# A change to a kernel

A Trainium2 kernel in raw Bass. Each change is traced through the code before it is run; then its result is given, and at the end why.

## The inputs

From the reference program:

~~~python
D_MODEL = 1024
BATCH = 1
SEQ = 1024
DEPTH = 1
DEC_BATCH = 8
DEC_SEQ = 1
PAST_LEN = 8192
PAGE_SIZE = 128
MIX_WIDTH = D_MODEL
A_WIDTH = 3 * MIX_WIDTH // 8
A_HEADS = 4
A_HEAD_DIM = A_WIDTH // A_HEADS
CHUNK = 128
B_WIDTH = 3 * MIX_WIDTH // 8
B_BLOCKS = 8
B_BLOCK_DIM = B_WIDTH // B_BLOCKS
CONV_WIDTH = 4
LRU_C = 8.0
C_WIDTH = MIX_WIDTH - A_WIDTH - B_WIDTH
C_HEADS = 4
C_HEAD_DIM = C_WIDTH // C_HEADS
N_MEM = 256
IN_WIDTH = 3 * A_WIDTH + 2 * B_WIDTH + 2 * C_WIDTH
EPS = 1e-6
kernel_name = "hymba_gmlp_rglru_memxattn_step"
_drawn_inputs = setup_inputs
def setup_inputs(seed: int = 0) -> dict:
    key = jax.random.key(seed)
    ks = jax.random.split(key, 32)
    f32 = jnp.float32
    nrm = lambda k, s, sc: jax.random.normal(k, s, f32) * sc
    a_init = jax.random.uniform(ks[20], (DEPTH, B_WIDTH), f32, 0.9, 0.999)
    return {
        "x_prompt": nrm(ks[0], (BATCH, SEQ, D_MODEL), 1.0),
        "x_sample": nrm(ks[1], (DEC_BATCH, DEC_SEQ, D_MODEL), 1.0),
        "mem_prompt": nrm(ks[2], (BATCH, N_MEM, D_MODEL), 1.0),
        "cache_mem_k": nrm(ks[3], (DEPTH, DEC_BATCH, N_MEM, C_HEADS, C_HEAD_DIM), 1.0),
        "cache_mem_v": nrm(ks[4], (DEPTH, DEC_BATCH, N_MEM, C_HEADS, C_HEAD_DIM), 1.0),
        "state_conv": nrm(ks[5], (DEPTH, DEC_BATCH, CONV_WIDTH - 1, B_WIDTH), 1.0),
        "state_h": nrm(ks[6], (DEPTH, DEC_BATCH, B_WIDTH), 0.5),
        "g_pre": 1.0 + nrm(ks[7], (DEPTH, D_MODEL), 0.02),
        "g_post": 1.0 + nrm(ks[8], (DEPTH, D_MODEL), 0.02),
        "w_in": nrm(ks[9], (DEPTH, D_MODEL, IN_WIDTH), D_MODEL ** -0.5),
        "w_out": nrm(ks[10], (DEPTH, MIX_WIDTH, D_MODEL), MIX_WIDTH ** -0.5),
        "g_v": 1.0 + nrm(ks[11], (DEPTH, A_WIDTH), 0.02),
        "w_s": nrm(ks[12], (DEPTH, A_HEADS, CHUNK, CHUNK), CHUNK ** -0.5),
        "b_s": 1.0 + nrm(ks[13], (DEPTH, A_HEADS, CHUNK), 0.02),
        "w_conv": nrm(ks[14], (DEPTH, CONV_WIDTH, B_WIDTH), CONV_WIDTH ** -0.5),
        "b_conv": nrm(ks[15], (DEPTH, B_WIDTH), 0.01),
        "w_a": nrm(ks[16], (DEPTH, B_BLOCKS, B_BLOCK_DIM, B_BLOCK_DIM), B_BLOCK_DIM ** -0.5),
        "b_a": nrm(ks[17], (DEPTH, B_WIDTH), 0.01),
        "w_x": nrm(ks[18], (DEPTH, B_BLOCKS, B_BLOCK_DIM, B_BLOCK_DIM), B_BLOCK_DIM ** -0.5),
        "b_x": nrm(ks[19], (DEPTH, B_WIDTH), 0.01),
        "lru_lambda": jnp.log(a_init) - jnp.log1p(-a_init),
        "g_mem": 1.0 + nrm(ks[21], (DEPTH, D_MODEL), 0.02),
        "w_mk": nrm(ks[22], (DEPTH, D_MODEL, C_WIDTH), D_MODEL ** -0.5),
        "w_mv": nrm(ks[23], (DEPTH, D_MODEL, C_WIDTH), D_MODEL ** -0.5),
    }
def setup_inputs(seed=0):
    import zlib
    import numpy as np
    out = dict(_drawn_inputs(seed))
    spreads = {}
    factors = {'g_post': 38.735,
     'g_v': 25.641,
     'b_s': 45.084,
     'b_a': 22.797,
     'b_x': 8.0,
     'g_mem': 20.508,
     'cache_mem_k': 3.904,
     'cache_mem_v': 3.118}
    for name, (base, spread) in spreads.items():
        noise = np.random.default_rng([zlib.crc32(name.encode()), seed]).standard_normal(out[name].shape)
        drawn = base * np.exp(spread * noise) if base else spread * noise
        out[name] = __import__('jax').numpy.asarray(drawn.astype(out[name].dtype))
    for name, factor in factors.items():
        out[name] = (out[name] * factor).astype(out[name].dtype)
    return out
~~~

## The kernel

This version passes the check below. Parts that the changes do not touch are left out, as marked.

~~~python
from contextlib import ExitStack
import numpy as np
import concourse.bass as bass
from concourse import mybir
F = mybir.dt.float32
R = mybir.dt.float32r
ALU = mybir.AluOpType
ACT = mybir.ActivationFunctionType
AX = mybir.AxisListType
P = 128
DM = 1024
NT, NS = 1024, 8
TT = NT + NS
KT = DM // P
NG = 3
GN = TT // NG
NCH = NT // P
LASTC = TT - P
WF = 2 * P
NL = 32
EPS = 1e-6
NM, MT = 256, 2
NH, HD = 4, 64
AH, AD = 4, 96
AW = AH * AD
# ... lines 26 to 39 left out
GD, GS = 3 * P, 5 * 32
GW = GD + GS + P
class Tally:
    def __init__(self, eng, sem):
        self.eng, self.sem, self.base, self.k = eng, sem, 0, 0
# ... lines 45 to 47 left out
    def wait(self):
        self.eng.wait_ge(self.sem, self.base + self.k)
# ... lines 50 to 52 left out
def build(nc, d):
    with ExitStack() as ctx:
        def sb(name, shape, dt=F):
            return ctx.enter_context(nc.sbuf_tensor(name, shape, dt))
        def sem(name):
            return ctx.enter_context(nc.semaphore(name))
        x_hi, x_lo = sb("x_hi", [P, KT, TT], R), sb("x_lo", [P, KT, TT], R)
        w_stage = sb("w_stage", [P, 2, DM])
        w_hi, w_lo = sb("w_hi", [P, 2, DM], R), sb("w_lo", [P, 2, DM], R)
        rstdB = sb("rstdB", [P, TT])
        probs = sb("probs", [P, TT])
        with nc.sbuf_tensor("kv", [P, TT], F) as kvf:
# ... lines 65 to 76 stand in the diff
        ones = kvf[:, 4 * P:5 * P]
        p_s = sb("p_s", [32, NM])[:, :]
        par = sb("par", [P, N_PAR])
        ssq, rstd = sb("ssq", [P, MT]), sb("rstd", [P, MT])
        ssv, rstdv = sb("ssv", [P, 36]), sb("rstdv", [P, 36])
        negm = sb("negm", [P, 4])
        sums, rsum = sb("sums", [P, 4]), sb("rsum", [P, 4])
# ... lines 84 to 88 left out
        ps = ctx.enter_context(nc.psum_tensor("ps", [P, 8, 512], F))
        with nc.sbuf_tensor("mixT", [P, KT, TT], F) as mixT, \
             nc.sbuf_tensor("zT", [P, 11, TT], F) as zT, \
             nc.sbuf_tensor("x_ring", [P, 2, TT], F) as x_ring, \
             nc.sbuf_tensor("probsT", [P, TT], F) as probsT:
# ... lines 94 to 122 left out
        zf = zT[:, :, :].rearrange("p a b -> p (a b)")
        memT = zf[:, 2 * TT:2 * TT + KT * NM].rearrange("p (k m) -> p k m", k=KT)
        w_mem = zf[:, 4 * TT:4 * TT + KT * 512].rearrange("p (k m) -> p k m", k=KT)
        mem_nat = zf[:, 8 * TT:8 * TT + MT * DM].rearrange("p (k m) -> p k m", k=MT)
# ... lines 127 to 150 stand in the diff
        def wo_source(n):
            if n in (0, 1, 7):
                return w_stage[:, n % 7, :]
            return wo_early[:, n - 2, :] if n < 6 else zT[:, 0, 0:DM]
        def pc(name, i=0, n=1):
            return par[:, PAR[name] + i:PAR[name] + i + n]
        par_in, rows_in, gatew_in, wsT_in, memn_in = map(sem, (
            "par_in", "rows_in", "gatew_in", "wsT_in", "memn_in"))
        memT_in = [sem(f"memT_in{i}") for i in range(4)]
        wm_in = [sem(f"wm_in{i}") for i in range(4)]
# ... lines 161 to 169 stand in the diff
            "kv_stored", "conv_stored", "h_stored", "vs_stored", "ys_stored"))
        const_set, w_masked, wlo_done, qc_done, xsq_done, whi_done, xhi_done = map(sem, (
            "const_set", "w_masked", "wlo_done", "qc_done", "xsq_done", "whi_done", "xhi_done"))
        xlo_done, memg_done, root_done, xsum_done, rstdB_done = map(sem, (
            "xlo_done", "memg_done", "root_done", "xsum_done", "rstdB_done"))
        kvp_done, kv_done, kTp_done, khi_done, klo_done, vhi_done, vlo_done = map(sem, (
            "kvp_done", "kv_done", "kTp_done", "khi_done", "klo_done", "vhi_done", "vlo_done"))
        mhi_done, mlo_done, wmlo_done = map(sem, ("mhi_done", "mlo_done", "wmlo_done"))
# ... lines 178 to 181 left out
        z_done, z_used, rstdp_done = map(sem, ("z_done", "z_used", "rstdp_done"))
        gcsig_done = sem("gcsig_done")
        sc_done, negm_done, p_done, pTp_done, pThi_done, pTlo_done = map(sem, (
            "sc_done", "negm_done", "p_done", "pTp_done", "pThi_done", "pTlo_done"))
        rsum_done, pn_done, pv_done, fix_done, c_done = map(sem, (
            "rsum_done", "pn_done", "pv_done", "fix_done", "c_done"))
        lam_done, elam_done, nsp_done, conv_done = map(sem, ("lam_done", "elam_done", "nsp_done", "conv_done"))
        gate_done, gate_used, vt_done, vt_used = map(sem, ("gate_done", "gate_used", "vt_done", "vt_used"))
# ... lines 190 to 192 left out
        y_half, ysq_half, yg_half, y_last, x_free = map(sem, ("y_half", "ysq_half", "yg_half", "y_last", "x_free"))
        (oshi_done, os_done, ys_done, yslo_done, ysum_done, yssq_done, ysroot_done, ys_ready,
         xs_in) = map(sem, (
            "oshi_done", "os_done", "ys_done", "yslo_done", "ysum_done", "yssq_done",
            "ysroot_done", "ys_ready", "xs_in"))
        vsq_done, vsum_done, vroot_done, vr_done, vn_done = map(sem, (
            "vsq_done", "vsum_done", "vroot_done", "vr_done", "vn_done"))
        gasig_done, ga_done, gar_done = map(sem, ("gasig_done", "ga_done", "gar_done"))
        sp_done, mix_done, mT_done, a_done = map(sem, ("sp_done", "mix_done", "mT_done", "a_done"))
# ... lines 202 to 210 stand in the diff
            "y_done", "ysq_done", "yms_done", "yroot_done", "y_used", "y_ready"))
        dve_own, act_own = sem("dve_own"), sem("act_own")
        block = ctx.enter_context(nc.Block())
        @block.sync
        def _(sp):
# ... lines 216 to 228 stand in the diff
                    sp.dma_start(w_stage[:, k - 2, WF:DM], d["w_tiles"][k - 2, :, WF:DM]).then_inc(w_in[k - 2], 16)
                sp.dma_start(mixT[:, k, :], d["xT"][:, k, :]).then_inc(ktile_in[k], 16)
            sp.wait_ge(wlo_done, 1)
            load_w(2, 0)
            for i in range(4):
                kk = slice(2 * i, 2 * i + 2)
# ... lines 235 to 237 left out
            sp.wait_ge(wlo_done, 2)
            load_w(3, 1)
            sp.dma_start(rows[:, :], d["rows"].partition_broadcast(P)).then_inc(rows_in, 16)
            sp.dma_start(wsT[:, :, :], d["wsT"]).then_inc(wsT_in, 16)
            sp.dma_start(gate_w[:, :, :], d["gate_w"]).then_inc(gatew_in, 16)
            for u in range(2):
                sp.wait_ge(wlo_done, 3 + u)
                load_w(4 + u, u)
# ... lines 246 to 257 stand in the diff
                    load_w(i * 2 + (6 + u), u)
            for j in range(3):
                sp.wait_ge(z_used, 3 * (T_XB + j + 1))
                sp.dma_start(d["o_conv"][:, j, :], zT[:, 2 + j, NT - 3:TT]).then_inc(conv_stored, 16)
            sp.dma_start(d["o_st"], pc("st_conv", 0, 72)).then_inc(h_stored, 16)
            for m in (12, 13, 14, 15):
                sp.wait_ge(wlo_done, m - 1)
                load_w(m, m % 2)
            sp.wait_ge(wlo_done, 15)
            load_w(16, 0)
            sp.wait_ge(vn_done, 3)
            sp.dma_start(d["o_vs"], v_tok[P - NS:P, 8, :]).then_inc(vs_stored, 16)
            sp.wait_ge(wlo_done, 16)
            load_w(17, 1)
# ... lines 272 to 278 stand in the diff
            def load_wo(n):
                sp.dma_start(wo_source(n), d["w_out"][K_ORDER[n]]).then_inc(ktile_in[n], 16)
            for n in range(4, 6):
# ... lines 282 to 294 stand in the diff
            sp.dma_start(d["o_h"], h_last[:, :, :]).then_inc(h_stored, 16)
            def load_x(c0, slot):
                sp.dma_start(x_ring[:, slot, 0:DM], d["x_all"][bass.ds(c0, P), :]).then_inc(x_in[slot], 16)
# ... lines 298 to 301 left out
            sp.wait_ge(cache_read, 2 * NS)
# ... lines 303 to 305 left out
            with sp.Fori(0, 3) as i:
                for v in range(2):
                    u = 1 - v
                    sp.wait_ge(y_ready, i * 2 + (v + 1))
                    sp.dma_start(d["o_y"][bass.ds(i * (2 * P) + v * P, P), :], y_out[:, u, :]).then_inc(y_stored[u], 16)
# ... lines 311 to 327 left out
        def _(pe):
            def parts(g, slot, k, cols, x, bank):
                wk = slice(k * P, (k + 1) * P)
                for n, (w, xx) in enumerate(((w_hi, x_hi), (w_hi, x_lo), (w_lo, x_hi))):
                    last = pe.matmul(ps[:, bank, 0:GN], w[:, slot, wk], xx[:, k, cols],
                                     start=(x == 0 and n == 0), stop=(x == KT - 1 and n == 2))
                return last
            def gemm(m, g, slot, between=None):
# ... lines 336 to 339 left out
                for x, k in enumerate(K_ORDER if last_use else range(KT)):
                    last = parts(g, slot, k, slice(g * GN, (g + 1) * GN), x, g)
# ... lines 342 to 358 left out
            def start_tiles(m, k):
# ... lines 360 to 363 left out
                for g in range(NG):
                    if m == 0 and k in (1, 2):
                        pe.wait_ge(xglo_done, k * NG + g + 1)
                    last = parts(g, m, k, slice(g * GN, (g + 1) * GN), k, 3 * m + g)
# ... lines 368 to 388 left out
            for k in range(KT):
                pe.wait_ge(mlo_done, k // 2 + 1)
                pe.wait_ge(wmlo_done, k // 2 + 1)
                for mt in range(MT):
                    for n, (a, w) in enumerate(((memT_hi, w_mem_hi), (memT_lo, w_mem_hi),
                                                (memT_hi, w_mem_lo))):
                        last = pe.matmul(ps[:, 3 + mt, :], a[:, k, mt * P:(mt + 1) * P], w[:, k, :],
# ... lines 396 to 400 left out
            for t in range(2):
                for mt in range(MT):
                    last = pe.transpose(ps[:, 5, t * NM + mt * P:t * NM + (mt + 1) * P],
# ... lines 404 to 411 left out
            def values():
                for h in range(NH):
                    even = h % 2 == 0
                    main, low = (slice(HD, 3 * HD), slice(0, 2 * HD))[::1 if even else -1]
                    out = ps[:, 6 + h // 2, (h % 2) * 256:(h % 2 + 1) * 256]
                    for mt in range(MT):
                        x = 2 * h + mt
                        pe.matmul(out, v_z[mt][:, h, main], pT_hi[h // 2][:, x % 4, :],
                                  start=(mt == 0), stop=False, skip_group_check=True)
                        last = pe.matmul(out, v_z[mt][:, h, low], pT_lows[:, x, :],
                                         start=False, stop=(mt == 1), skip_group_check=True)
                last.then_inc(pv_done, 1)
            def sample_scores(n):
                if n == 0:
                    pe.wait_ge(qb_done, 4)
# ... lines 427 to 435 stand in the diff
                for u in range(2):
                    m, s = i * 2 + (ATT0 + u), i * 2 + u
                    pe.wait_ge(qc_done, s * 2 + 2)
                    for t in range(2):
                        for hh in range(2):
                            out = ps[:, 3 + hh, t * NM:(t + 1) * NM]
                            pe.matmul(out, q_st[:, u, hh, t, :], k_hh[:, hh, t, :], start=True, stop=False)
                            last = pe.matmul(out, q_st[:, u, hh, t, :], k_ll[:, hh, t, :], start=False, stop=True)
                            if t == 1:
                                last.then_inc(sc_done, 1)
# ... lines 446 to 453 left out
                    for b in range(2):
                        pe.wait_ge(pn_done, s * 4 + (2 + 2 * b))
                        for n in range(4):
                            last = pe.transpose(ps[:, 5 + b, n * P:(n + 1) * P],
# ... lines 458 to 471 left out
            def gates(j, g):
                pe.wait_ge(glo_done, (3, 6, 8)[j])
                for gate in range(2):
# ... lines 475 to 479 left out
                    at = (GD + 32, GD + GS, GD)[j]
# ... lines 481 to 484 left out
                    if j == 1:
                        pe.matmul(out, gw_hi[:, gate, next_w], strips[j][:, cols], start=False, stop=False)
                        last = pe.matmul(out, gw_lo[:, gate, next_w], strips[j][:, cols], start=False, stop=True)
                    else:
                        rows_in_use = slice(0, 96 if j == 0 else P)
                        last = pe.matmul(out, gw_hi[rows_in_use, gate, next_w], strips[j][rows_in_use, cols],
# ... lines 491 to 496 left out
            def v_transpose(c):
# ... lines 498 to 501 left out
                for j in range(3):
                    last = pe.transpose(ps[:, 6 + c % 2, j * P:(j + 1) * P],
                                        zT[:, 5 + j, col0(c):col0(c) + P], ident[:, :])
                last.then_inc(vt_done, 1)
            for g in range(NG):
                gemm(12, g, 0)
                v_transpose(3 * g)
                v_transpose(3 * g + 1)
# ... lines 510 to 522 stand in the diff
            def spatial(c):
                pe.wait_ge(vn_done, c // 4 + 1)
                pe.wait_ge(vt_used if c < 2 else mix_done, 9 if c < 2 else c - 1)
                for h in range(AH):
                    last = pe.matmul(ps[:, 6 + c % 2, h * AD:(h + 1) * AD], wsT[:, h, :],
                                     v_tok[:, c, h * AD:(h + 1) * AD], start=True, stop=True)
                last.then_inc(sp_done, 1)
# ... lines 530 to 536 left out
            for g in range(NG):
                gemm(15 + (g + 1) // 3, (g + 1) % 3, 1 - (g + 1) // 3)
                if g == 1:
                    pe.wait_ge(sp_norm, 1)
                    pe.wait_ge(gate_used, 12)
                    for mt in range(MT):
                        last = pe.matmul(ps[:, 5, mt * 32:(mt + 1) * 32], p_s[:, mt * P:(mt + 1) * P],
                                         ident[0:32, 0:32], start=True, stop=True)
                    last.then_inc(s3_done, 1)
                for c in range(3 * g, 3 * g + 3):
                    pe.wait_ge(mix_done, 9)
# ... lines 548 to 550 left out
                        pe.wait_ge(gate_used, 12)
                    for j in range(3):
# ... lines 553 to 569 stand in the diff
                    if first:
                        pe.wait_ge(wo_done, x + 1)
                    for n in range(2):
                        last = product(u, k, n, x)
                last.then_inc(y_done, 1)
            def product(u, k, n, x):
                ok, cols = slice(k * P, (k + 1) * P), slice(n * 512, (n + 1) * 512)
                for part, (o, w) in enumerate(((o_hi, wo_hi), (o_hi, wo_lo), (o_lo, wo_hi))):
                    last = pe.matmul(ps[:, 3 * u + n, :], o[:, u, ok], w[:, k, cols],
# ... lines 579 to 583 left out
            for x, k in enumerate(K_ORDER):
                for n in range(2):
# ... lines 586 to 588 left out
                    last = pe.matmul(ps[0:NL, 6 + n, :], o_s[:, k, 0:NL], wo_lo[:, k, cols],
# ... lines 590 to 597 left out
            for n in range(2):
                for x, k in enumerate(K_ORDER):
                    last = product(0, k, n, x)
                last.then_inc(y_half, 1)
        @block.scalar
        def _(act):
# ... lines 604 to 664 left out
            for mt in range(MT):
                act.activation(v_z[mt][:, :, HD:2 * HD], kv[:, mt, 256:512].rearrange("p (h n) -> p h n", h=NH),
                               ACT.Copy).then_inc(vhi_done, 1)
            def split_q(c0, slot):
                for hh in range(2):
                    r = slice(hh * HD, (hh + 1) * HD)
                    act.activation(q_st[r, slot, hh, :, :], zT[r, 0:2, bass.ds(c0, P)], ACT.Copy).then_inc(qhi_done, 1)
# ... lines 672 to 674 left out
            for src in range(2):
                for hh in range(2):
                    r, to = slice(hh * HD, (hh + 1) * HD), (hh + src) % 2
                    act.activation(k_hh[to * HD:(to + 1) * HD, hh, :, :],
                                   ps[r, 5, :].rearrange("p (t n) -> p t n", t=2), ACT.Copy,
                                   scale=-HD ** -0.5).then_inc(khi_done, 1)
            act.wait_ge(const_set, 10)
# ... lines 682 to 694 stand in the diff
                act.wait_ge(kv_stored, 16)
                act.wait_ge(pv_done, pair + 1)
                act.activation(fix[0:HD, :, :], ps[HD:P, 6:8, 0:256], ACT.Copy).then_inc(fix_done, 1)
                act.activation(fix[HD:P, :, :], ps[0:HD, 6:8, 256:512], ACT.Copy).then_inc(fix_done, 1)
            def attention(s, u, after=None, samples=()):
                for h in range(NH):
# ... lines 701 to 708 left out
                for h in range(NH):
                    act.activation(probs[:, h * NM:(h + 1) * NM], probs[:, h * NM:(h + 1) * NM], ACT.Copy,
                                   scale=rsum[:, h:h + 1]).then_inc(pn_done, 1)
# ... lines 712 to 718 stand in the diff
                                   ps[:, 5 + b, :].rearrange("p (x q) -> p x q", x=4), ACT.Copy).then_inc(pThi_done, 1)
# ... lines 720 to 726 stand in the diff
                    corrections(i)
                attention(i * 2 + (v + 1), 1 - v, i * (2 * P) + (v + 2) * P, samples)
            two_more(0, 0, (6, 7))
            act.wait_ge(cache_read, NS)
            act.activation(p_s, ps[32:64, 7, 0:NM], ACT.Copy).then_inc(s1c_done, 1)
            act.wait_ge(snegm_done, 1)
            act.activation(p_s, p_s, ACT.Exp, bias=sst[:, 1:2], scale=HD ** -0.5,
                           accum_out=sst[:, 2:3]).then_inc(sp_exp, 1)
# ... lines 735 to 739 left out
            act.activation(gw_hi[:, :, :], gate_w[:, :, :], ACT.Copy).then_inc(ghi_done, 1)
# ... lines 741 to 759 left out
            def decay(j):
                act.wait_ge(gate_used, 6 * (j + 1))
                act.wait_ge(placed, 2 * j)
                act.activation(s_th, s_rs[j], ACT.Tanh, scale=nsp[:, j:j + 1]).then_inc(decay_done, 1)
                act.activation(s_a2, s_rs[j], ACT.Exp, scale=lt[:, 5, j:j + 1]).then_inc(decay_done, 1)
                act.wait_ge(decay_done, 3 * j + 2)
                act.activation(s_rs[j], s_rs[j], ACT.Exp, scale=nsp[:, j:j + 1]).then_inc(decay_done, 1)
# ... lines 767 to 772 left out
            def root_b(j):
                act.wait_ge(rest_done, j + 1)
                act.activation(s_th, s_th, ACT.Sqrt, scale=-1.0).then_inc(root_b_done, 1)
# ... lines 776 to 806 left out
            root_b(0)
            gate_sigmoids(1, 0)
            gate_sigmoids(1, 1)
# ... lines 810 to 821 stand in the diff
                act.wait_ge(z_used, 3 * (T_GB + g + 1))
# ... lines 823 to 833 stand in the diff
            def y_stats(c, u):
# ... lines 835 to 837 left out
                act.activation(probs[:, 0:DM].rearrange("p (a b) -> p a b", a=2), ps[:, 3 * u:3 * u + 2, :],
# ... lines 839 to 884 left out
        def _(pool):
# ... lines 886 to 926 left out
            pool.affine_select(out=wsT[:, :, :], in_=wsT[:, :, :], compare_op=ALU.is_ge, fill=0.0, base=0,
                               pattern=[[0, AH], [1, P]], channel_multiplier=-1).then_inc(w_masked, 1)
# ... lines 929 to 941 left out
            pool.wait_ge(scan_done, 2)
# ... lines 943 to 948 stand in the diff
            def low_o(c0, slot):
                pool.tensor_tensor(o_lo[:, slot, :].rearrange("p (k n) -> p k n", k=KT),
                                   mixT[:, :, bass.ds(c0, P)],
                                   o_hi[:, slot, :].bitcast(F).rearrange("p (k n) -> p k n", k=KT),
                                   ALU.subtract).then_inc(o_done, 1)
            def add_x(c, u, arrived):
                pool.wait_ge(y_used, c + 2)
                pool.wait_ge(x_in[u], arrived)
                pool.tensor_tensor(y_out[:, u, :], y_out[:, u, :], x_ring[:, u, 0:DM], ALU.add).then_inc(y_ready, 1)
# ... lines 958 to 960 left out
            pool.tensor_tensor(o_s[:, :, NL:2 * NL], mixT[:, :, TT - NL:TT], o_s[:, :, 0:NL].bitcast(F),
                               ALU.subtract).then_inc(os_done, 1)
# ... lines 963 to 971 left out
        def _(dve):
# ... lines 973 to 979 left out
            def grp(g):
                return slice(g * GN, (g + 1) * GN)
# ... lines 982 to 1043 left out
            for hh in range(2):
                r = slice(hh * HD, (hh + 1) * HD)
                for to in range(2):
                    dve.scalar_tensor_tensor(k_ll[to * HD:(to + 1) * HD, hh, :, :],
                                             ps[r, 5, :].rearrange("p (t n) -> p t n", t=2), -HD ** -0.5,
                                             k_hh[r, hh, :, :].bitcast(F), ALU.mult, ALU.subtract).then_inc(klo_done, 1)
            def gate_c(j):
                dve.wait_ge(gcsig_done, j + 1)
                dve.tensor_tensor(mixT[:, 6 + j, :], mixT[:, 6 + j, :], sig_c[j], ALU.mult)
            for g in range(NG):
                evac(3, g, mixT[:, 7, grp(g)])
            dve.wait_ge(q_done, 2)
            for t in range(2):
                for hh in range(2):
# ... lines 1058 to 1069 stand in the diff
                dve.wait_ge(s2_done, 1)
                own.link(dve.tensor_reduce(sst[:, 0:1], p_s, AX.X, ALU.max))
                dve.tensor_scalar(sst[:, 1:2], sst[:, 0:1], -HD ** -0.5, None, ALU.mult).then_inc(snegm_done, 1)
            def sample_norm():
                dve.wait_ge(sp_exp, 1)
                own.link(dve.reciprocal(sst[:, 3:4], sst[:, 2:3]))
                dve.tensor_scalar(p_s, p_s, sst[:, 3:4], None, ALU.mult).then_inc(sp_norm, 1)
            def attended(pair):
                dve.wait_ge(fix_done, 2 * pair + 2)
                own.mark(dve.tensor_tensor(fix[0:HD, :, :], ps[0:HD, 6:8, 0:256], fix[0:HD, :, :], ALU.add))
                dve.tensor_tensor(fix[HD:P, :, :], ps[HD:P, 6:8, 256:512], fix[HD:P, :, :], ALU.add).then_inc(pv_read, 1)
# ... lines 1081 to 1086 left out
            def attend(m, s, dst, between=(None,) * 3, samples=()):
                u = s % 2
                for hh in range(2):
                    dve.wait_ge(sc_done, s * 2 + (hh + 1))
                    dve.tensor_reduce(negm[:, 2 * hh:2 * hh + 2],
                                      ps[:, 3 + hh, :].rearrange("p (t n) -> p t n", t=2), AX.X,
# ... lines 1093 to 1099 stand in the diff
                    between[0]()
                evac(m, 0, dst(0))
                if between[1]:
                    between[1]()
                evac(m, 1, dst(1))
                for b in range(2):
                    dve.wait_ge(pThi_done, s * 2 + (b + 1))
                    dve.tensor_tensor(pT_lows[:, 4 * b:4 * b + 4, u * P:(u + 1) * P],
                                      ps[:, 5 + b, :].rearrange("p (x q) -> p x q", x=4),
                                      pT_hi[b][:, :, u * P:(u + 1) * P].bitcast(F), ALU.subtract).then_inc(pTlo_done, 1)
                if between[2]:
                    between[2]()
                evac(m, 2, dst(2))
            def convolve(j):
# ... lines 1114 to 1127 left out
                def third():
                    own.wait()
# ... lines 1130 to 1137 stand in the diff
                attend(m, m - ATT0, lambda g: zT[:, m - 2, grp(g)], convolve(m - 7))
            def decay_rates():
                dve.wait_ge(elam_done, 1)
                own.link(dve.tensor_scalar(lt[:, 3, :], lt[:, 1, :], 2.0, None, ALU.add))
# ... lines 1142 to 1178 left out
            def rest(j):
                dve.wait_ge(decay_done, 3 * (j + 1))
                dve.scalar_tensor_tensor(s_th, s_a2, 1.0, s_th, ALU.add, ALU.mult).then_inc(rest_done, 1)
            def scan(j):
                dve.wait_ge(root_b_done, j + 1)
                dve.wait_ge(ixc_done, j + 1)
                r, i = s_rs[j], s_is[j]
                own.link(dve.tensor_tensor(i, i, s_th, ALU.mult))
                dve.tensor_tensor_scan(s_th[:, 0:NT], r[:, 0:NT], i[:, 0:NT], 0.0, ALU.mult, ALU.add).then_inc(scan_done, 1)
                own.link(dve.tensor_tensor(s_th[:, NT:TT], r[:, NT:TT], pc("st_h", 8 * j, 8), ALU.mult))
                dve.tensor_tensor(s_th[:, NT:TT], s_th[:, NT:TT], i[:, NT:TT], ALU.add).then_inc(scan_done, 1)
# ... lines 1190 to 1210 left out
            def mixed(c):
                vc = v_tok[:, c, :].rearrange("p (h n) -> p h n", h=AH)
# ... lines 1213 to 1215 left out
            def mixed_samples():
                vc = v_tok[:, NCH, :].rearrange("p (h n) -> p h n", h=AH)
# ... lines 1218 to 1250 left out
            def times_a(c):
                dve.wait_ge(mT_done, c + 1)
                n, a = (P, 0) if c < NCH else (NS, P - NS)
                dve.tensor_tensor(mixT[:, 0:3, c * P:c * P + n],
                                  ps[:, MIX_BANKS[c % 3], 0:AW].rearrange("p (j n) -> p j n", j=3)[:, :, a:a + n],
                                  mixT[:, 0:3, c * P:c * P + n], ALU.mult).then_inc(a_done, 1)
            dve.wait_ge(gar_done, 3)
            dve.wait_ge(gate_done, 12)
            evac(15, 0, zT[:, 10, grp(0)])
# ... lines 1260 to 1275 stand in the diff
                dve.tensor_tensor(out, ps[:, g, 0:GN], out, ALU.mult).then_inc(z_used, 1)
            dve.wait_ge(a_done, 9)
            def close_b(j):
                dve.wait_ge(placed, 2 * (j + 1))
                dve.wait_ge(gbm_done, j + 1)
                dve.tensor_tensor(mixT[:, 3 + j, :], mixT[:, 3 + j, :], zT[:, 8 + j, :], ALU.mult).then_inc(b_done, 1)
            for g in range(NG):
# ... lines 1283 to 1295 stand in the diff
                dve.wait_ge(wohi_done, n + 1)
                dve.tensor_tensor(wo_lo[:, k, 0:DM], wo_source(n), wo_hi[:, k, 0:DM].bitcast(F),
                                  ALU.subtract).then_inc(wo_done, 1)
            times_u(18, 0)
            times_u(18, 1)
# ... lines 1301 to 1311 stand in the diff
                low_wo(n)
# ... lines 1313 to 1323 left out
            dve.tensor_tensor(y_s, ps[0:NL, 6:8, :], probsT[0:NL, 0:DM].rearrange("p (a b) -> p a b", a=2),
                              ALU.add).then_inc(ysum_done, 1)
# ... lines 1326 to 1333 left out
            base = own.base + own.k
# ... lines 1335 to 1382 left out
        for at, width, out, rows in ((GD, 32, 256, ((32, 224), (64, 224), (96, 224))),
                                     (GD + GS - 32, 32, 96, ((0, 128), (32, 128), (64, 128))),
                                     (GD + GS, P, 128, ((0, 256), (32, 256), (64, 96), (96, 96)))):
# ... lines 1386 to 1417 left out
    hh = r["o_h"].transpose(1, 0, 2).reshape(AW, 1 + NS)
# ... lines 1419 to 1423 left out
~~~

## The check

Each version is built for the chip and then run in the instruction-level simulator with its race detector on. The run must end, and the outputs must be finite and agree with the reference within bounds. A version can fail by a data race, a semaphore race, a deadlock, NaN or inf, wrong values, a read of memory that it has not written, or a refusal by the build. The simulator fills memory that was never written with NaN and refuses most reads of bytes that still belong to an earlier tile.

## Change 1, to the kernel above

~~~diff
--- before.py
+++ after.py
@@ -65,12 +65,13 @@
             pass
         s_r1 = sb("s_r1", [P, TT], R)
         kv = kvf[:, 0:MT * 512].rearrange("p (m n) -> p m n", m=MT)
-        small_T = sb("small_T", [P, 64])
-        rows = sb("rows", [P, AW + 8])
+        fold = sb("fold", [64, 32])
         with nc.sbuf_tensor("gate_w", [P, 2, GW], F) as gate_w:
             pass
         gw_lo, gw_hi = sb("gw_lo", [P, 2, GW], R), sb("gw_hi", [P, 2, GW], R)
-        wsT = sb("wsT", [P, AH, P])
+        with nc.sbuf_tensor("rows", [P, AW + 8], F) as rows, nc.sbuf_tensor("wsT", [P, AH, P], F) as wsT:
+            pass
+        pv_r = sb("pv_r", [P, 1024], R)
         ident = sb("ident", [P, P])
         eps = sb("eps", [P, 1])
         fix = kvf[:, 0:4 * P].rearrange("p (t n) -> p t n", t=2)
@@ -127,24 +128,27 @@
         sig_c = (zT[:, 3, :], zT[:, 4, :])
         v_tok = zf[:, TT:TT + 9 * AW].rearrange("p (c n) -> p c n", c=9)
         v_sq = probsT[:, 0:2 * AW].rearrange("p (c n) -> p c n", c=2)
-        cache_ring = zf[:, 5 * TT:5 * TT + 6 * 512].rearrange("p (c n) -> p c n", c=6)
         wo_early = zf[:, TT:TT + 4 * DM].rearrange("p (c n) -> p c n", c=4)
         x_s, y_s = zT[0:NL, 8, 0:DM], kv[0:NL, :, :]
         y_out = zf[:, 5 * TT:5 * TT + 2 * DM].rearrange("p (c n) -> p c n", c=2)
         g_post = zf[:, 7 * TT:7 * TT + DM]
         s_r, s_i, s_th = zT[:, 0, :], probs[:, :], probsT[:, :]
         s_a2, s_sig = x_ring[:, 0, :], zT[:, 1, :]
-        pT_s = small_T[:, :].rearrange("p (m n) -> p m n", m=2)
         s_rs, s_is = (s_r, zT[:, 5, :], s_r), (s_i, zT[:, 6, :], s_i)
         qs = gw_hi[:, :, :].rearrange("p a b -> p (a b)")[:, 0:1024].rearrange("p (t n) -> p t n", t=2)
+        v_sum = probs[0:64, 0:NM]
+        pv_s = pv_r[:, :].rearrange("p (m n) -> p m n", m=2)
+        def pv_halves(m, low):
+            base = pv_s[:, m, 32 * low:32 * low + 480]
+            return bass.AP(tensor=base.tensor, offset=base.offset, ap=[list(base.ap[0]), [68, NS], [1, NH]])
         def qs_cols(t, hh, low):
             c0 = 2 * t + hh + 32 * low
             return qs[hh * HD:(hh + 1) * HD, t, c0:c0 + 68 * (NS - 1) + 1:68]
-        def k_raw(n):
+        def c_raw(n):
             return zf[:, 5 * TT + 1024 * (n % 3):5 * TT + 1024 * (n % 3) + 512]
-        def k_low(n):
+        def c_low(n):
             return z4_r[:, TT + 1024 * (n % 3):TT + 1024 * (n % 3) + 512]
-        def k_high(n):
+        def c_high(n):
             return z4_r[:, TT + 1024 * (n % 3) + 512:TT + 1024 * (n % 3) + 1024]
         o_hi, o_lo = w_hi, w_lo
         wo_hi, wo_lo = x_hi, x_lo
@@ -161,9 +165,10 @@
         ktile_in = [sem(f"ktile_in{k}") for k in range(KT)]
         w_in = [sem(f"w_in{i}") for i in range(2)]
         x_in = [sem(f"x_in{i}") for i in range(2)]
-        c_in = [sem(f"cache_in{i}") for i in range(6)]
-        KEYS_IN = (3, 3, 2, 0, 0, 0)
+        c_in = [sem(f"cache_in{i}") for i in range(3)]
         qshi_done, ckhi_done, cklo_done = map(sem, ("qshi_done", "ckhi_done", "cklo_done"))
+        pv_zero, pvhi_done, pvlo_done, fold_done, vs_read, vfold_done = map(sem, (
+            "pv_zero", "pvhi_done", "pvlo_done", "fold_done", "vs_read", "vfold_done"))
         gpost_in = sem("gpost_in")
         y_stored = [sem(f"y_stored{i}") for i in range(2)]
         kv_stored, conv_stored, h_stored, vs_stored, ys_stored = map(sem, (
@@ -202,9 +207,9 @@
         decay_done, rest_done, root_b_done, scan_done, placed = map(sem, (
             "decay_done", "rest_done", "root_b_done", "scan_done", "placed"))
         gbsig_done, b_done = map(sem, ("gbsig_done", "b_done"))
-        qb_done, s1c_done, s2_done, snegm_done, sp_exp, sp_norm, s3_done, s3c_done, cs_done = map(sem, (
+        qb_done, s1c_done, s2_done, snegm_done, sp_exp, sp_norm, s3_done, cs_done = map(sem, (
             "qb_done", "s1c_done", "s2_done", "snegm_done", "sp_exp", "sp_norm", "s3_done",
-            "s3c_done", "cs_done"))
+            "cs_done"))
         cache_read = sem("cache_read")
         wohi_done, wo_done, ohi_done, o_done = map(sem, ("wohi_done", "wo_done", "ohi_done", "o_done"))
         y_done, ysq_done, yms_done, yroot_done, y_used, y_ready = map(sem, (
@@ -216,13 +221,10 @@
             def load_w(m, slot):
                 sp.dma_start(w_stage[:, slot, :], d["w_tiles"][m]).then_inc(w_in[slot], 16)
             def load_cache(n):
-                if n >= 6:
-                    sp.wait_ge(cache_read, NS + n - 5)
-                sp.dma_start(cache_ring[:, n % 6, :], d["vc"][n]).then_inc(c_in[n % 6], 16)
-            def load_k(n):
                 if n >= 3:
                     sp.wait_ge(cache_read, n - 2)
-                sp.dma_start(k_raw(n), d["kcT"][n]).then_inc(c_in[n % 3], 16)
+                src = d["kcT"][n] if n < NS else d["vc"][n - NS]
+                sp.dma_start(c_raw(n), src).then_inc(c_in[n % 3], 16)
             sp.dma_start(w_first, d["w_first"]).then_inc(wfirst_in, 16)
             for k in range(KT):
                 if k in (2, 3):
@@ -246,12 +248,12 @@
             sp.wait_ge(kv_done, 2)
             sp.dma_start(d["o_kv"], kv).then_inc(kv_stored, 16)
             for n in range(3):
-                load_k(n)
+                load_cache(n)
             for u in range(2):
                 sp.wait_ge(wlo_done, 5 + u)
                 load_w(6 + u, u)
                 for n in (3, 4, 5) if u == 0 else (6, 7):
-                    load_k(n)
+                    load_cache(n)
             with sp.Fori(1, 3) as i:
                 for u in range(2):
                     sp.wait_ge(wlo_done, i * 2 + (5 + u))
@@ -272,7 +274,7 @@
             sp.wait_ge(wlo_done, 17)
             load_w(18, 0)
             sp.wait_ge(scan_done, 4)
-            for n in range(6):
+            for n in range(NS, NS + 3):
                 load_cache(n)
             sp.wait_ge(mT_done, 9)
             sp.wait_ge(a_done, 9)
@@ -282,13 +284,16 @@
                 load_wo(n)
             sp.wait_ge(wlo_done, 18)
             load_wo(1)
-            sp.wait_ge(wlo_done, 19)
-            load_wo(0)
-            load_cache(6)
-            load_cache(7)
+            load_cache(NS + 3)
+            load_cache(NS + 4)
             sp.wait_ge(gbm_done, 3)
             for n in range(2, 4):
                 load_wo(n)
+            load_cache(NS + 5)
+            sp.wait_ge(wlo_done, 19)
+            load_wo(0)
+            load_cache(NS + 6)
+            load_cache(NS + 7)
             sp.wait_ge(scan_done, 6)
             load_wo(6)
             sp.wait_ge(placed, 6)
@@ -427,9 +432,9 @@
                 pe.wait_ge(cklo_done, n + 1)
                 for t in range(2):
                     keys, at, ends = slice(t * NM, (t + 1) * NM), n * 64, n == NS - 1 and t == 1
-                    pe.matmul(ps[0:64, 7, 0:NM], qs[:, t, at:at + 64], k_high(n)[:, keys],
+                    pe.matmul(ps[0:64, 7, 0:NM], qs[:, t, at:at + 64], c_high(n)[:, keys],
                               start=(n == 0 and t == 0), stop=ends, skip_group_check=True)
-                    last = pe.matmul(ps[0:32, 7, 0:NM], qs[:, t, at:at + 32], k_low(n)[:, keys],
+                    last = pe.matmul(ps[0:32, 7, 0:NM], qs[:, t, at:at + 32], c_low(n)[:, keys],
                                      start=False, stop=ends, skip_group_check=True)
                 last.then_inc(cache_read, 1)
             def two_chunks(i, samples=((), (), ())):
@@ -510,13 +515,15 @@
                 gates(0, g)
                 v_transpose(3 * g + 2)
             def sample_values(n):
-                pe.wait_ge(c_in[n % 6], 16 * (n // 6 + 1 + KEYS_IN[n % 6]))
-                for t in range(2):
-                    at = (t * NS + n) * NH
-                    for mt in range(MT):
-                        last = pe.matmul(ps[:, 7, at:at + NH],
-                                         cache_ring[:, n % 6, mt * NM + t * P:mt * NM + (t + 1) * P],
-                                         pT_s[:, mt, n * NH:(n + 1) * NH], start=(mt == 0), stop=(mt == 1))
+                if n == 0:
+                    pe.wait_ge(pvlo_done, 1)
+                pe.wait_ge(cklo_done, NS + n + 1)
+                for mt in range(MT):
+                    rest, at, ends = slice(mt * NM, (mt + 1) * NM), n * 64, n == NS - 1 and mt == 1
+                    pe.matmul(ps[0:64, 7, 0:NM], pv_s[:, mt, at:at + 64], c_high(NS + n)[:, rest],
+                              start=(n == 0 and mt == 0), stop=ends, skip_group_check=True)
+                    last = pe.matmul(ps[0:32, 7, 0:NM], pv_s[:, mt, at:at + 32], c_low(NS + n)[:, rest],
+                                     start=False, stop=ends, skip_group_check=True)
                 last.then_inc(cache_read, 1)
             for g in range(NG):
                 gemm(13, g, 1)
@@ -553,17 +560,23 @@
                         last = pe.transpose(ps[:, MIX_BANKS[c % 3], j * P:(j + 1) * P],
                                             v_tok[:, c, j * P:(j + 1) * P], ident[:, :])
                     last.then_inc(mT_done, 1)
-            pe.wait_ge(s3c_done, 1)
             for g in range(1, NG):
                 gemm(16, g, 0)
                 pe.wait_ge(a_done, 9)
                 gates(2, g - 1)
-            for g, samples in enumerate(((0, 1), (2,), (3, 4), (5,), (6,), (7,))):
+            sample_values(0)
+            for g, samples in enumerate(((1,), (2,), (3, 4), (5,), (6, 7), ())):
                 gemm(17 + g // 3, g % 3, 1 - g // 3)
                 if g == 0:
                     gates(2, 2)
                 for n in samples:
                     sample_values(n)
+            pe.wait_ge(vs_read, 1)
+            pe.wait_ge(fold_done, 1)
+            for t in range(2):
+                last = pe.matmul(ps[:, 7, NM + t * 32:NM + (t + 1) * 32], v_sum[:, t * P:(t + 1) * P], fold[:, :],
+                                 start=True, stop=True)
+            last.then_inc(vfold_done, 1)
             def project(c, u, first=False):
                 pe.wait_ge(o_done, c + 1)
                 for x, k in enumerate(K_ORDER):
@@ -682,13 +695,13 @@
             for t in range(2):
                 for hh in range(2):
                     act.activation(qs_cols(t, hh, 0), zT[hh * HD:(hh + 1) * HD, t, NT:TT], ACT.Copy).then_inc(qshi_done, 1)
-            def high_k(n):
+            def high_c(n):
                 act.wait_ge(c_in[n % 3], 16 * (n // 3 + 1))
-                act.activation(k_high(n), k_raw(n), ACT.Copy).then_inc(ckhi_done, 1)
+                act.activation(c_high(n), c_raw(n), ACT.Copy).then_inc(ckhi_done, 1)
             for j in range(2):
                 if j == 1:
                     for n in range(3):
-                        high_k(n)
+                        high_c(n)
                 act.wait_ge(z_used, 3 * (T_GC + j + 1))
                 act.activation(sig_c[j], mixT[:, 6 + j, :], ACT.Sigmoid).then_inc(gcsig_done, 1)
             def corrections(pair):
@@ -712,7 +725,7 @@
                 if after is not None:
                     split_q(after, 1 - u)
                 for n in samples:
-                    high_k(n)
+                    high_c(n)
                 for b in range(2):
                     act.wait_ge(pTp_done, s * 2 + (b + 1))
                     act.activation(pT_hi[b][:, :, u * P:(u + 1) * P],
@@ -720,7 +733,7 @@
             split_tile(ATT0 + 1)
             attention(0, 0, P)
             for n in (3, 4, 5):
-                high_k(n)
+                high_c(n)
             def two_more(i, v, samples=()):
                 split_w(i * 2 + (ATT0 + 2 + v), v, i * 16 + 64)
                 if v == 1:
@@ -810,12 +823,15 @@
             place(0)
             split_tile(16)
             gate_sigmoids(1, 2)
+            decay(1)
+            root_b(1)
             strip_highs(strips[2], ((tail, tail, 1), (tail, third, 1)))
             split_xc(2)
-            decay(1)
             act.wait_ge(s3_done, 1)
-            act.activation(small_T[:, :], ps[:, 5, 0:64], ACT.Copy).then_inc(s3c_done, 1)
-            root_b(1)
+            act.wait_ge(pv_zero, 1)
+            for mt in range(MT):
+                act.activation(pv_halves(mt, 0), ps[:, 5, mt * 32:(mt + 1) * 32].rearrange("p (n h) -> p n h", n=NS),
+                               ACT.Copy).then_inc(pvhi_done, 1)
             split_tile(17)
             act.wait_ge(mT_done, 9)
             for g in range(NG):
@@ -823,11 +839,19 @@
                 act.wait_ge(gbm_done, g)
                 act.activation(s_sig, zT[:, 8 + g, :], ACT.Sigmoid).then_inc(gbsig_done, 1)
                 gate_sigmoids(2, g)
+                for n in ((0,), (1, 2), (3,))[g]:
+                    high_c(NS + n)
             place(1)
             split_tile(18)
+            high_c(NS + 4)
             decay(2)
+            high_c(NS + 5)
             root_b(2)
+            for n in (6, 7):
+                high_c(NS + n)
             place(2)
+            act.wait_ge(cache_read, 2 * NS)
+            act.activation(v_sum, ps[0:64, 7, 0:NM], ACT.Copy).then_inc(vs_read, 1)
             def split_o(c0, slot):
                 act.activation(o_hi[:, slot, :].rearrange("p (k n) -> p k n", k=KT),
                                mixT[:, :, bass.ds(c0, P)], ACT.Copy).then_inc(ohi_done, 1)
@@ -943,6 +967,9 @@
             times_rstd(2)
             low_w(16, 0)
             keep_xc(1)
+            pool.wait_ge(mix_done, 9)
+            pool.memset(pv_r[:, :].bitcast(F), 0.0).then_inc(pv_zero, 1)
+            pool.wait_ge(scan_done, 4)
             low_w(17, 1)
             low_w(18, 0)
             keep_xc(2)
@@ -1058,12 +1085,10 @@
                     dve.wait_ge(qshi_done, 2 * t + hh + 1)
                     dve.tensor_tensor(qs_cols(t, hh, 1), zT[hh * HD:(hh + 1) * HD, t, NT:TT],
                                       qs_cols(t, hh, 0).bitcast(F), ALU.subtract).then_inc(qb_done, 1)
-            def low_k(n):
-                dve.wait_ge(ckhi_done, n + 1)
-                dve.tensor_tensor(k_low(n), k_raw(n), k_high(n).bitcast(F), ALU.subtract).then_inc(cklo_done, 1)
-            def low_ks(*samples):
+            def low_cs(*samples):
                 for n in samples:
-                    low_k(n)
+                    dve.wait_ge(ckhi_done, n + 1)
+                    dve.tensor_tensor(c_low(n), c_raw(n), c_high(n).bitcast(F), ALU.subtract).then_inc(cklo_done, 1)
             def sample_bias():
                 dve.wait_ge(s1c_done, 1)
                 dve.tensor_tensor(p_s, ps[0:32, 7, 0:NM], p_s, ALU.add).then_inc(s2_done, 1)
@@ -1093,7 +1118,7 @@
                                       ALU.min).then_inc(negm_done, 1)
                 if u == 0 and s > 0:
                     attended(s // 2 - 1)
-                low_ks(*samples)
+                low_cs(*samples)
                 dve.wait_ge(p_done, s * 4 + 4)
                 dve.reciprocal(rsum[:, :], sums[:, :]).then_inc(rsum_done, 1)
                 if between[0]:
@@ -1130,8 +1155,8 @@
                     tap(3).then_inc(conv_done, 1)
                 return first, second, third
             attend(ATT0, 0, lambda g: zT[:, 2, grp(g)],
-                   (lambda: gate_c(0), lambda: gate_c(1), lambda: low_ks(3, 4, 5)), (0, 1, 2))
-            attend(5, 1, lambda g: zT[:, 3, grp(g)], (None, lambda: low_ks(6, 7), sample_bias))
+                   (lambda: gate_c(0), lambda: gate_c(1), lambda: low_cs(3, 4, 5)), (0, 1, 2))
+            attend(5, 1, lambda g: zT[:, 3, grp(g)], (None, lambda: low_cs(6, 7), sample_bias))
             sample_norm()
             attend(6, 2, lambda g: zT[:, 4, grp(g)])
             for m in (7, 8, 9):
@@ -1260,16 +1285,21 @@
             evac(15, 1, zT[:, 10, grp(1)])
             for c in range(3):
                 times_a(c)
+            rest(1)
+            scan(1)
             evac(15, 2, zT[:, 10, grp(2)])
             for c in range(3, 6):
                 times_a(c)
-            rest(1)
             strip_lows(strips[2], ((tail, second, 1),), 8)
-            dve.wait_ge(rest_done, 2)
             low_xc(2)
+            for mt in range(MT):
+                dve.wait_ge(pvhi_done, mt + 1)
+                low = dve.tensor_tensor(pv_halves(mt, 1), ps[:, 5, mt * 32:(mt + 1) * 32].rearrange("p (n h) -> p n h", n=NS),
+                                        pv_halves(mt, 0).bitcast(F), ALU.subtract)
+            low.then_inc(pvlo_done, 1)
+            dve.tensor_tensor(fold[:, :], ident[0:64, 0:32], ident[0:64, 32:64], ALU.add).then_inc(fold_done, 1)
             for c in range(6, 9):
                 times_a(c)
-            scan(1)
             def times_u(m, g):
                 out = mixT[:, m - T_U, grp(g)]
                 dve.wait_ge(z_done, 3 * m + g + 1)
@@ -1283,13 +1313,19 @@
                 times_u(16, g)
                 dve.wait_ge(gbsig_done, g + 1)
                 dve.tensor_tensor(zT[:, 8 + g, :], zT[:, 8 + g, :], s_sig, ALU.mult).then_inc(gbm_done, 1)
+                if g > 0:
+                    low_cs(*((NS,), (NS + 1, NS + 2))[g - 1])
             times_u(17, 0)
+            low_cs(NS + 3)
             close_b(0)
+            low_cs(NS + 4)
+            times_u(17, 1)
             rest(2)
-            times_u(17, 1)
+            low_cs(NS + 5)
             close_b(1)
             times_u(17, 2)
             scan(2)
+            low_cs(NS + 6, NS + 7)
             close_b(2)
             def low_wo(n):
                 k = K_ORDER[n]
@@ -1301,11 +1337,11 @@
             low_wo(0)
             low_wo(1)
             times_u(18, 2)
-            dve.wait_ge(cache_read, 2 * NS)
+            dve.wait_ge(vfold_done, 1)
             for t in range(2):
                 for hh in range(2):
                     r = slice(hh * HD, (hh + 1) * HD)
-                    got = ps[r, 7, t * 32:(t + 1) * 32].rearrange("p (n h) -> p n h", h=NH)[:, :, 2 * t + hh]
+                    got = ps[r, 7, NM + t * 32:NM + (t + 1) * 32].rearrange("p (n h) -> p n h", h=NH)[:, :, 2 * t + hh]
                     dve.tensor_tensor(mixT[r, 6 + t, NT:TT], got, mixT[r, 6 + t, NT:TT],
                                       ALU.mult).then_inc(cs_done if t + hh < 2 else y_used, 1)
             for n in range(2, KT):
~~~

### Trace

1. Hunks in order.
- Allocation: `small_T` goes. `fold` [64,32] comes. `rows` and `wsT` are released, and `pv_r` [P,1024] R is allocated after them.
- Views: `cache_ring` and `pT_s` go. `v_sum`, `pv_s` and `pv_halves` come. `k_raw/k_low/k_high` become `c_*`.
- Semaphores: `c_in` goes from 6 to 3, `s3c_done` goes, six are added.
- SP: one `load_cache` for 16 tiles, with wo loads reordered.
- PE: `sample_values` gets split operands into `ps[0:64, 7, 0:NM]`, then a fold matmul.
- ACT: `high_c`, `decay(1)`/`root_b(1)` earlier, `pv_halves` copies, a `v_sum` copy.
- Pool: a memset and two waits.
- DVE: `low_cs`, `rest(1)`/`scan(1)` earlier, low halves, `fold`, a `vfold_done` wait.

2. Space. Before: 256 + 1568 + 2048 = 3872 bytes. After: 128 + 4096 = 4224, so +352. Large tensors: x_hi/x_lo 66048, w_stage 8192, w_hi/w_lo 16384, rstdB, probs and kv 12384, gw 10752, pv_r and fold 4224, ident 512, p_s 1024, mixT 33024, zT 45408, x_ring 8256, probsT 4128; sum 210336. The Trainium skill's SBUF page gives about 208 KiB usable, 212992. `N_PAR` and lines 84 to 88 are left out, so the total cannot be closed. It is tight, and no printed line shows an excess.

3. Does `pv_r` overwrite live `rows` or `wsT`? The first write is `pool.memset(pv_r[:, :].bitcast(F), 0.0)`, after `pool.wait_ge(mix_done, 9)`. `spatial(c)` reads wsT for c up to 7, feeding `mixed`; nine counts cover eight chunks and the samples, whose body is partly unseen. ACT waits `pv_zero` before its copies, so zeros precede the data.

4. `pv_halves` indices. The base is 480 wide; the last element is 68*7+3 = 479. Low: 32+479 = 511, inside the 512 of one m. For sample n the high column is 64n + (4n+h) and the low one is 64n + 32 + (4n+h). The stationary slice `at:at+64` with at = 64n therefore puts high at row 4n+h and low at row 32+4n+h: n=0 rows 0..3, n=3 rows 12..15, n=7 rows 28..31. Others are zero.

5. Accumulation. Only n=0, mt=0 has start, on partitions 0..63 of bank 7. The low matmul, rows 0..31, has `start=False` and adds. `gemm` writes banks 0..2. The transposes in `MIX_BANKS` are finished by `a_done` 9, waited before `gates(2, 0)`. The gates' banks are left out, but `gates(0, g)` runs among `v_transpose` calls that use banks 6 and 7.

6. Fold. `ident[0:64,0:32] + ident[0:64,32:64]` has a one at (k, k mod 32). The matmul of `v_sum[:, t*P:(t+1)*P]`, K=64, by `fold` gives [128,32] with hi plus lo per (n,h), at column 256+32t. The readers use `NM + t * 32`, then index 2t+hh. Old meaning kept. t=1's start clears bits, not t=0's data. `vs_read` orders the ACT read before this write to bank 7.

7. Cache ring. `load_cache(n)` waits `cache_read` n-2. Load 8 waits 6, load 11 waits 9 (tile 8 consumed), load 15 waits 13 (tile 12 consumed). `high_c(n)` waits 16*(n//3+1): n=8 is 48 on c_in[2]; n=15 is 96 on c_in[0], whose loads are 0,3,6,9,12,15. No two loads of one slot are in flight. Bytes 5*TT to 5*TT+3072 are the old ring's, still behind `scan_done` 4. `z4_r` is defined out of sight; its offsets are unchanged.

8. Deadlock? DVE `rest(1)` needs ACT `decay(1)`, now ahead of the s3 wait; `scan(1)` needs `root_b(1)`, also ahead. Pool sets `pv_zero` before waiting `scan_done` 4, so ACT reaches `split_tile(17)`. `sample_values(0)` needs cklo 9, made in DVE's g=1 trip from ACT's g=0 `high_c(8)`. DVE's g=2 trip needs only the sigmoid that ACT issues before `gate_sigmoids(2, 2)`. Tile 11 needs cache_read 9 and `wlo_done` 18, both reachable.

9. The tail. `high_c(13)` needs load 13: `gbm_done` 3 and cache_read 11, given by sample 2 after gemm(17,1). Loads 14 and 15 need 12 and 13, from samples 3 and 4 after gemm(17,2), which needs `times_u(16, 2)` only. `scan(2)` precedes `low_cs(NS + 6, NS + 7)`; `root_b(2)` precedes ACT's last highs. `place(2)` then cache_read 16 then `vs_read`; PE folds after gemm(18,2). No cycle.

10. `v_sum` lies in `probs`, which is `s_i` for j=2. cache_read 16 needs cklo 16, issued on DVE after `scan(2)`, so the scan's reads are over. `y_stats` rewrites probs later; projections follow the fold on PE.

11. With `s3c_done` gone, what keeps bank 5? Its readers are the ACT copies and DVE low halves. The latter precede `times_a(8)` on the strict FIFO of VectorE, and PE waits `a_done` 9 before further gates. That closes write after read.

12. ACT against DVE in bank 5: DVE waits `pvhi_done, mt + 1`. For mt=0 it may read `ps[:, 5, 0:32]` while ACT reads columns 32:64. Both are reads, of disjoint bytes. The Trainium skill's PSUM page says that on the chip even read against read in one bank and quadrant collides. Nothing printed orders the two. No values race, and whether the simulator counts two reads as a conflict is not shown. It remains the main suspicion.

13. Operand legality: Pool's memset is in SBUF; both halves are written as R; DVE takes one PSUM input; the fold operands are both F and start at partition 0. `.bitcast(F)` on the strided view has matching widths.

14. Weighing: layout, sums, slot counts and queue order all close. Open are the read-read overlap in bank 5, which would be met as a bank conflict, and the near-full SBUF. The riskiest new access whose order closes is the reuse of `rows`/`wsT` by `pv_r`, closed by `pool.wait_ge(mix_done, 9)`. The forecast is a pass, with a bank conflict as the likeliest failure.

Verdict before the run: it passes the check (chance of passing: 66 in 100).

### Result

The version failed with a data race.

~~~text
PsumBankConflict: PSUM bank conflict (core 0): DVE READ(ps) and the earlier Activation READ(ps) both use PSUM bank 5, partitions 0-31, and nothing orders them: the earlier instruction is Activation instruction #241 and engine DVE is only synchronized with Activation instructions through #240.
Prior Instruction I-2710 : ACT Activation out=[dt.float32r@pv_r_set+512:[[1024, 128], [68, 8], [1, 4]]] in=[dt.float32@ps_set+2592:[[4096, 128], [1, 32]], 0, 1, 0] func=ActivationFunctionType.Copy  update:S[pvhi_done]++1
Current Instruction I-3577 : DVE TensorTensor wait:S[pvhi_done]>=1 out=[dt.float32r@pv_r_set+32:[[1024, 128], [68, 8], [1, 4]]] in=[dt.float32@ps_set+2560:[[4096, 128], [1, 32]], dt.float32@pv_r_set:[[1024, 128], [68, 8], [1, 4]]] op=AluOpType.subtract 
~~~

## Trying a fix

Step 12 found this. Activation #241 is the second `pv_halves` copy (`mt` = 1, output at `pv_r_set+512`). The DVE subtraction for `mt` = 0 waits `S[pvhi_done]>=1`, which covers only #240. The repair tried here makes the first subtraction wait for both copies.

~~~diff
--- before.py
+++ after.py
@@ -1294,5 +1294,5 @@
             low_xc(2)
             for mt in range(MT):
-                dve.wait_ge(pvhi_done, mt + 1)
+                dve.wait_ge(pvhi_done, MT)
                 low = dve.tensor_tensor(pv_halves(mt, 1), ps[:, 5, mt * 32:(mt + 1) * 32].rearrange("p (n h) -> p n h", n=NS),
                                         pv_halves(mt, 0).bitcast(F), ALU.subtract)
~~~

`MT` is 2, the number of increments of `pvhi_done`, so both ACT reads of bank 5 end before DVE first reads it. ACT issues both copies back to back and neither needs DVE, so no cycle arises, and no bytes are added. The later bank 7 accesses are ordered by `cache_read`, `vs_read` and `vfold_done`. What remains is a second fault behind this one, in the value accumulation or in an ordering that rests on left-out lines; a pass is likelier. Chance of passing: 82 in 100.

The patched version passed the check.

The run confirms that waiting for `MT` closes the conflict and that no second fault stood behind it; the patched version was not run on a chip. The patch cures the fault. It gives up only the overlap of the first low half with the second copy. The forecast's "neither needs DVE" is false: both copies follow `s3_done`, for which PE waits `sp_norm` from DVE. They do not need DVE's low halves, so no cycle arises.

## Why change 1 failed

The deciding rule is the message's, and the Trainium skill's PSUM page agrees: two engines may not access one bank and quadrant together, reads against reads included. Before the change ACT made a single copy out of these columns, PE waited for it with `s3c_done`, and DVE did not read them.

On a chip. A chip would be harmed if the reads did overlap: that page measured ScalarE-read against VectorE-read, disjoint columns too, as raising `PSUM_COLLISION`, with colliding readers mostly getting wrong data. This kernel on a chip: not run.

The trace in hindsight. Step 12 found the exact pair, quoted `pvhi_done, mt + 1`, and cited the page's read-against-read rule. It then kept the pair as "the main suspicion" but did not count it as a fault, because "whether the simulator counts two reads as a conflict is not shown", and step 14 forecast a pass with a bank conflict as the likeliest failure. The check's wording does not name a PSUM bank conflict, but the result counts it as a data race, and the page says disjoint columns still collide.

Step 11 cleared bank 5 only against later PE writes.

Step 7's "tile 8 consumed" for load 11 is right, as `cache_read` 9 counts tile 8, read by `sample_values(0)`; its "Bytes 5*TT to 5*TT+3072" are float elements, not bytes. Step 8's "needs only the sigmoid" is too narrow: DVE's g=2 trip also runs `low_cs(NS + 1, NS + 2)`, which needs `ckhi_done` 11 from ACT's g=1 trip. Step 9 leaves out `wlo_done` 19, which SP waits before loads 14 and 15. Neither makes a cycle. Step 6's orientation is right too: `v_sum` is the stationary operand, K = 64. Step 2's printed sum, 210336, rechecks. Step 14's other open point, SBUF space, was not a fault: the failing version built and ran to the conflict, and the patched version keeps the same allocation.

To carry over. When a change makes a second engine access a PSUM bank and quadrant that another engine also accesses, check that every pair of their accesses is ordered one way or the other, not only the pair in which one needs the other's result. Disjoint columns and read-only access do not excuse it.
